# A change to a kernel

A Trainium2 kernel in raw Bass. Each change is traced through the code before it is run; then its result is given, and at the end why.

## The inputs

From the reference program:

~~~python
D_MODEL = 1024
BATCH = 1
SEQ = 1024
DEPTH = 2
DEC_BATCH = 8
DEC_SEQ = 1
PAST_LEN = 4096
PAGE_SIZE = 128
HEAD_DIM = 64
ROT_DIM = HEAD_DIM // 4
ROPE_THETA = 500000.0
DILATED_GROUPS = ((128, 1), (512, 4), (2048, 16))
N_GROUPS_A = len(DILATED_GROUPS)
N_HEADS_A = D_MODEL // HEAD_DIM
N_HEADS_B = D_MODEL // HEAD_DIM
N_KV_HEADS_B = 2
GQA_B = N_HEADS_B // N_KV_HEADS_B
WINDOW_B = 128
BLOCK_B = 128
D_FF = 2816
CONV_W = 3
N_MIXERS = 2
N_LAYERS_A = (DEPTH + 1) // 2
N_LAYERS_B = DEPTH // 2
ALPHA = (2.0 * DEPTH) ** 0.25
BETA = (8.0 * DEPTH) ** -0.25
LN_EPS = 1e-5
NEG_INF = -1e30
SCALE = 1.0 / math.sqrt(HEAD_DIM)
kernel_name = "hybrid_dilated_swa_sink_convffn_step"
~~~

The reference program's inputs, by name, type and shape:

~~~text
x_prompt: float32 [1, 1024, 1024]
x_sample: float32 [8, 1, 1024]
cache_a1: float32 [1, 8, 2, 128, 16, 64]
cache_a2: float32 [1, 8, 2, 512, 16, 64]
cache_a3: float32 [1, 8, 2, 2048, 16, 64]
cache_b: float32 [1, 8, 2, 128, 2, 64]
state_ffn: float32 [2, 8, 2, 2816]
w_qkv_a: float32 [1, 1024, 9216]
w_o_a: float32 [1, 1024, 1024]
w_qkv_b: float32 [1, 1024, 1280]
b_qkv_b: float32 [1, 1280]
sinks_b: float32 [1, 16]
w_o_b: float32 [1, 1024, 1024]
b_o_b: float32 [1, 1024]
w_up: float32 [2, 1024, 5632]
conv_w: float32 [2, 3, 2816]
conv_b: float32 [2, 2816]
w_down: float32 [2, 2816, 1024]
ln_g: float32 [2, 2, 1024]
ln_b: float32 [2, 2, 1024]
~~~

## The kernel

This version passes the check below. Parts that the changes do not touch are left out, as marked.

~~~python
import math
from contextlib import ExitStack
import numpy as np
import concourse.bass as bass
from concourse import mybir
F32 = mybir.dt.float32
F32R = mybir.dt.float32r
ALU = mybir.AluOpType
ACT = mybir.ActivationFunctionType
AX_X = mybir.AxisListType.X
P = 128
D = 1024
SEQ = 1024
NS = 8
T = SEQ + NS
# ... lines 16 to 25 left out
DFF = 2816
ALPHA = (2.0 * 2) ** 0.25
LN_EPS = 1e-5
SCALE = 1.0 / math.sqrt(HD)
# ... lines 30 to 33 left out
FT = DFF // P
CHUNKS = ((0, 352), (352, 352), (704, T - 704))
NCH = len(CHUNKS)
CW = 352
# ... lines 38 to 40 left out
def need(eng, sem, count):
    if isinstance(count, int) and count <= 0:
        return
    eng.wait_ge(sem, count)
def need_apart(eng, sem, count, steps):
    need(eng, sem, count)
    if not isinstance(count, int):
        eng.sem_inc(steps)
# ... lines 49 to 83 left out
def mixer_a(nc, x_hi, x_lo, dram, s_roll):
    ctx = ExitStack()
    sems = []
    with ctx:
        def sb(name, shape, dt=F32):
            return ctx.enter_context(nc.sbuf_tensor("a_" + name, shape, dt))
# ... lines 90 to 133 left out
        s_const, s_xin, s_xhi, s_xlo, s_sel = (sem(x) for x in ("const", "xin", "xhi", "xlo", "selr"))
# ... lines 135 to 177 left out
        def _(sp_e):
# ... lines 179 to 186 left out
            for dst, name in ((cos, "cos"), (sin, "sin"), (mask, "mask_a"), (mask3, "mask_c"), (ident, "ident")):
                sp_e.dma_start(dst[:, :], dram[name]).then_inc(s_const, 16)
            sp_e.dma_start(vt[0:16, 0:QT * P], dram["sel"]).then_inc(s_const, 16)
# ... lines 190 to 218 left out
            def body(it, k):
                m = Item(it, k)
                for t in range(9):
# ... lines 222 to 231 left out
                    if m.projects and t - 1 in (0, 1, 2, 5):
# ... lines 233 to 238 left out
                        else:
                            sp_e.dma_start(dram["q_s"][m.g1][span(m.p1(P), P), :],
                                           qp[:, s % 2, width - NS:width]).then_inc(kq_out[s % 2], 16)
# ... lines 242 to 255 left out
        def _(act):
            def split_w(par, count, chunks):
                act.wait_ge(w_in[par], count)
                need(act, s_gemm, chunks)
                act.copy(w_hi[:, par], raw[:, par]).then_inc(s_whi, 1)
            split_w(0, 16, 0)
            for i in range(KT):
                act.wait_ge(s_xin, 96 if i < 6 else 16 * (i + 1))
                act.copy(x_hi[:, i, :], o[:, (i % 6) // NG, i % NG, :]).then_inc(s_xhi, 1)
            def copy_stats(q):
                need(act, s_sttr, q)
                need(act, s_stout, q * 16 + (-16))
                act.copy(stT[:, :], fb_bank[0:96, 0:P]).then_inc(s_stcp, 1)
# ... lines 269 to 271 left out
            def body(it, k):
                m = Item(it, k)
                for t in range(9):
                    if m.attends and t < 8:
# ... lines 276 to 283 left out
                        if t < 2:
                            need(act, s_vtr, m.n(2, t + 1))
                            need(act, s_vlo, m.n(2, t))
                            act.copy(vraw[:, :], v_bank[:, :]).then_inc(s_vev, 1)
# ... lines 288 to 303 left out
                    if m.projects:
# ... lines 305 to 313 left out
                        if t < 3:
                            act.copy(ev[:, t % 2, 0:width], bank[:, 0:width]).then_inc(s_evac, 1)
# ... lines 316 to 333 left out
                    if m.attends and t < 8:
                        c0 = (1 - blocks_before(m.g, t)) * 2 * P
                        need(act, s_ptr, m.n(8, t + 1))
                        act.copy(pt_hi[:, c0:], pt_bank[:, c0:]).then_inc(s_pthi, 1)
# ... lines 338 to 341 left out
        def _(pool):
            def body(it, k):
                m = Item(it, k)
                for t in range(9):
# ... lines 346 to 353 left out
                    if m.projects and 1 <= t <= 6:
# ... lines 355 to 358 left out
                        if k == -1 and t == 1:
                            pool.wait_ge(s_const, 16 * 6)
                        pool.tensor_tensor(t2[:, 0:width], ev[:, s % 2, 0:width], cos[:, off:off + width],
                                           ALU.mult).then_inc(s_t2, 1)
# ... lines 363 to 366 left out
                        pool.tensor_tensor(qp[:, s % 2, 0:width], rot[:, 0:width], t2[:, 0:width],
                                           ALU.add).then_inc(s_qp, 1)
# ... lines 369 to 377 left out
        def _(dve):
# ... lines 379 to 387 left out
            dve.wait_ge(s_const, 16 * 6)
# ... lines 389 to 404 left out
            def factors(q):
                need(dve, s_mw, q)
                den = sr[:, 1]
                for g in range(NG):
                    last = dve.tensor_tensor(plain(dd[:, g, :], g), plain(mw[:, g, :], g), natural(den, g), ALU.mult)
                step(q, 2, last)
                step(q, 3, dve.tensor_tensor(mt[:, :], dd[:, 0, :], dd[:, 1, :], ALU.add))
                step(q, 4, dve.tensor_tensor(mt[:, :], mt[:, :], dd[:, 2, :], ALU.add))
                step(q, 5, dve.reciprocal(mt[:, :], mt[:, :]))
                for g in range(NG):
                    last = dve.tensor_tensor(fw[:, g, :], mw[:, g, :], mt[:, :], ALU.mult)
# ... lines 416 to 419 left out
            def merge_tile(q, par, j):
# ... lines 421 to 424 left out
                dve.tensor_tensor(fbm[:, :, :], fb_bank[:, 0:NG * P].rearrange("p (g t) -> p g t", g=NG),
                                  o[:, par, :, j * P:(j + 1) * P], ALU.mult).then_inc(s_fbm, 1)
                need(dve, s_fbm, q * 8 + (j + 1 - 8))
                dve.tensor_reduce(o[:, par, 0, j * P:(j + 1) * P], fbm[:, :, :].rearrange("p g t -> p t g"),
                                  op=ALU.add, axis=AX_X).then_inc(s_fbr, 1)
            def body(it, k):
                m = Item(it, k)
                for t in range(9):
                    if m.attends and t < 8:
                        w0 = (1 - blocks_before(m.g, t)) * P
                        for h in range(2):
# ... lines 436 to 440 left out
                            dve.tensor_tensor_reduce(out=sp[:, h, w0:], in0=s_bank[h][:, w0:2 * P], in1=mk,
                                                     scale=1.0, scalar=3.0e38, op0=ALU.add, op1=ALU.min,
# ... lines 443 to 449 left out
                    if m.projects and 1 <= t <= 6:
# ... lines 451 to 456 left out
                        dve.tensor_tensor(rot[:, 0:width], rot[:, 0:width], sin[:, off:off + width],
                                          ALU.mult).then_inc(s_t1, 1)
# ... lines 459 to 473 left out
        def _(pe):
# ... lines 475 to 484 left out
            def body(it, k):
                m = Item(it, k)
                for t in range(9):
                    if m.attends and t < 8:
# ... lines 489 to 495 left out
                        if t == 0 and k == 0:
                            pe.wait_ge(s_const, 16 * 6)
# ... lines 498 to 551 left out
                spread_factors(PAIRS, j)
UP_BLOCKS = 2 * FT
DOWN_PIECES = (8, 8, 6)
FFN_BLOCKS = UP_BLOCKS + KT * len(DOWN_PIECES)
# ... lines 556 to 562 stand in the diff
        slots += [(kind, c, m, j) for m in range(FT) for j, kind in enumerate("gu")]
        slots += [("d", c, m, j) for m in range(KT) for j in range(len(DOWN_PIECES))]
    return slots
def stage_of(kind, c):
# ... lines 567 to 577 stand in the diff
    final = layer == 1
    slots = trunk_slots()
    with ctx:
        def sb(name, shape, dt=F32):
            return ctx.enter_context(nc.sbuf_tensor(f"t{layer}_" + name, shape, dt))
        def sem(name):
            return semaphore(nc, f"t{layer}_" + name, sems)
        banks = [ctx.enter_context(nc.psum_tensor(f"t{layer}_bank{i}", [P, 512], F32)) for i in range(8)]
        g_bank, u_bank, z_bank, mean_bank, var_bank = banks[0:2], banks[2:4], banks[4:6], banks[6], banks[7]
        h_hi = sb("h_hi", [P, FT, CW], F32R)
        h_lo = sb("h_lo", [P, FT, CW], F32R)
        raw = sb("raw", [P, RING, KT * P])
# ... lines 590 to 597 stand in the diff
        gbuf = sb("gbuf", [P, 2, CW + 2])
        acc = sb("acc", [P, 2, CW])
        hist = sb("hist", [P, FT, 2])
        gtail = sb("gtail", [P, FT, 2 + NS])
        state = sb("state", [P, FT, 2, NS])
        taps = sb("taps", [P, FT, 4])
# ... lines 604 to 607 left out
        s_const, s_bias, s_ohi, s_olo, s_set = (sem(x) for x in ("const", "bias", "ohi", "olo", "set"))
# ... lines 609 to 612 left out
        s_ze, s_zx, s_z, s_add = (sem(x) for x in ("ze", "zx", "z", "add"))
        s_gev, s_hist, s_save, s_cv, s_conv, s_silu, s_mul, s_hhi, s_hlo = (
            sem(x) for x in ("gev", "hist", "save", "cv", "conv", "silu", "mul", "hhi", "hlo"))
        s_mean, s_zc, s_sq, s_red, s_var, s_sd, s_rstd, s_norm, s_xhi, s_y, s_ln, s_out = (
            sem(x) for x in ("mean", "zc", "sq", "red", "var", "sd", "rstd", "norm", "xhi", "y", "lnd", "out"))
        def unit(c, m):
            return FT * c + m
        def z_index(kind, c, m):
            return KT * stage_of(kind, c) + m
        def block_of(kind, c, m, j):
            if kind == "o":
                return KT * c + m
            base = NCH * KT + FFN_BLOCKS * c
            return base + (UP_BLOCKS + 3 * m + j if kind == "d" else 2 * m + j)
        def pieces(b):
# ... lines 628 to 637 stand in the diff
            n = CHUNKS[c][1]
            stage = (h_hi, h_lo)[half]
            a = 8 * (c % 2) + 4 * half
            return f32(stage[:, 16:20, 0:n]), h_hi[:, a:a + 4, 0:n], h_lo[:, a:a + 4, 0:n]
        def two(ap, k, n):
            return ap[:, 2 * k:2 * k + 2, 0:n]
# ... lines 644 to 646 left out
        def _(sp):
# ... lines 648 to 669 left out
            for b in range(1, N_BLOCKS):
                kind, c, m, j = slots[b]
                load_w(b)
                if b == 3:
                    for dst, name in ((state[:, :, :, :], "state"), (taps[:, :, :], "taps"), (ln[:, :, :, :], "ln")):
                        sp.dma_start(dst, dram[name][layer]).then_inc(s_const, 16)
                if kind == "o" and m == 5 and c + 1 < NCH:
                    load_o(c + 1, 0)
                    load_o(c + 1, 1)
                if stored(stage_of("d", c - 1)) and kind == "g" and m == 6:
                    store_y = c - 1
                    off, n = CHUNKS[store_y]
                    need(sp, s_y, KT * (NCH + store_y + 1))
                    sp.dma_start(dram["yT"].rearrange("(m p) t -> p m t", p=P)[:, :, off:off + n],
                                 z[:, (NCH + store_y) % 2, :, 0:n]).then_inc(s_out, 16)
            need(sp, s_save, NCH * FT)
            sp.dma_start(dram["gT"][layer], gtail[:, :, :]).then_inc(s_out, 16)
            if final:
                off, n = CHUNKS[NCH - 1]
                for k in range(KT // 2):
                    need(sp, s_y, KT * (N_STAGES - 1) + 2 * k + 2)
                    sp.dma_start(two(dram["yT"].rearrange("(m p) t -> p m t", p=P)[:, :, off:off + n], k, n),
                                 two(z[:, (N_STAGES - 1) % 2], k, n)).then_inc(s_out, 16)
            need(sp, s_out, 16 * (1 + NCH - 1 + KT // 2 if final else 1))
        @block.scalar
        def _(act):
            def split(b):
# ... lines 697 to 699 left out
                act.copy(w_hi[:, b % RING, cols], raw[:, b % RING, cols]).then_inc(s_whi, 1)
            def split_o(c, half):
                src, hi, _ = o_part(c, half)
                act.wait_ge(o_in[half], 16 * (c + 1))
                act.copy(hi, src).then_inc(s_ohi, 1)
# ... lines 705 to 716 stand in the diff
                act.activation(acc[:, m % 2, 0:n], acc[:, m % 2, 0:n], ACT.Silu).then_inc(s_silu, 1)
            def high_h(c, m):
                n = CHUNKS[c][1]
                act.wait_ge(s_mul, unit(c, m) + 1)
                act.copy(h_hi[:, m, 0:n], acc[:, m % 2, 0:n]).then_inc(s_hhi, 1)
            def gate_rows(b, c, m):
                n = CHUNKS[c][1]
                act.wait_ge(s_blk, b)
                need(act, s_conv, unit(c, m) - 1)
                need(act, s_save, unit(c, m) - 1)
                act.copy(gbuf[:, m % 2, 2:2 + n], g_bank[m % 2][:, 0:n]).then_inc(s_gev, 1)
            def squares(stage, k):
                n, zz = CHUNKS[stage % NCH][1], z[:, stage % 2]
                act.wait_ge(s_zc, 4 * stage + k + 1)
                if k == 0:
                    need(act, s_red, 4 * stage)
# ... lines 733 to 740 stand in the diff
                need(act, s_norm, 4 * stage)
                act.activation(rstd[:, 0:n], var_bank[:, 0:n], ACT.Sqrt, bias=eps[:, 0:1]).then_inc(s_sd, 1)
            def high_x(stage, k):
                (off, n), part = CHUNKS[stage % NCH], stage // NCH
                act.wait_ge(s_norm, 4 * stage + k + 1)
                for m in (2 * k, 2 * k + 1):
                    if stored(stage):
                        act.activation(z[:, stage % 2, m, 0:n], z[:, stage % 2, m, 0:n], ACT.Identity,
                                       scale=ln[:, part, 0, m:m + 1], bias=ln[:, part, 1, m:m + 1]).then_inc(s_y, 1)
# ... lines 750 to 764 stand in the diff
            split(1)
            act.wait_ge(s_bias, 16)
            for b in range(N_BLOCKS):
# ... lines 768 to 770 left out
                if tile_before(b):
                    evacuate_z(b, *tile_before(b))
                if kind == "o" and m == 6 and c + 1 < NCH:
# ... lines 774 to 781 left out
                if kind == "d" and m == 0 and j == 0:
                    silu(c, FT - 1)
                if kind == "d" and m == 0 and j == 1:
# ... lines 785 to 795 stand in the diff
            pool.memset(mean_w[:, :], 1.0 / D).then_inc(s_set, 1)
            pool.memset(eps[:, :], LN_EPS).then_inc(s_set, 1)
            def split(b):
# ... lines 799 to 802 left out
            def add_z(kind, c, m):
                if m == 0:
                    return
                stage = stage_of(kind, c)
                zi, n, zp = z_index(kind, c, m), CHUNKS[c][1], stage % 2
                pool.wait_ge(s_z, zi + 1)
                if m == 1:
                    need(pool, s_mean, stage)
                else:
                    pool.wait_ge(s_add, 7 * stage + m - 1)
                first = z[:, zp, 0, 0:n] if m == 1 else sums[:, 0:n]
                pool.tensor_tensor(sums[:, 0:n], first, z[:, zp, m, 0:n], ALU.add).then_inc(s_add, 1)
            def low_h(c, m):
                n = CHUNKS[c][1]
# ... lines 817 to 826 stand in the diff
            split(0)
            for b in range(N_BLOCKS):
# ... lines 829 to 836 stand in the diff
                    if c > 0:
                        pool.wait_ge(s_save, unit(c - 1, m) + 1)
                    need(pool, s_conv, unit(c, m) - 1)
                    pool.tensor_copy(gbuf[:, m % 2, 0:2], hist[:, m, :]).then_inc(s_hist, 1)
                if kind == "u":
                    n = CHUNKS[c][1]
                    pool.wait_ge(s_gev, unit(c, m) + 1)
                    pool.wait_ge(s_hist, unit(c, m) + 1)
                    if c < NCH - 1:
                        pool.tensor_copy(hist[:, m, :], gbuf[:, m % 2, n:n + 2]).then_inc(s_save, 1)
                    else:
                        pool.tensor_copy(gtail[:, m, :], gbuf[:, m % 2, n - NS:n + 2]).then_inc(s_save, 1)
                    if m > 0:
                        low_h(c, m - 1)
                if kind == "d" and m == 0 and j == 1:
# ... lines 852 to 862 stand in the diff
                cols = slice(0, pieces(b) * P)
                dve.wait_ge(s_whi, b + 1)
                dve.tensor_tensor(w_lo[:, b % RING, cols], raw[:, b % RING, cols],
# ... lines 866 to 868 left out
                dve.wait_ge(s_ohi, 2 * c + half + 1)
                dve.tensor_tensor(lo, src, f32(hi), ALU.subtract).then_inc(s_olo, 1)
            def residual(kind, c, m):
# ... lines 872 to 894 stand in the diff
                a = acc[:, mp, 0:k]
                dve.wait_ge(s_gev, unit(c, m) + 1)
                dve.wait_ge(s_hist, unit(c, m) + 1)
# ... lines 898 to 923 stand in the diff
                dve.wait_ge(s_silu, unit(c, m) + 1)
                dve.tensor_tensor(acc[:, mp, 0:n], acc[:, mp, 0:n], u_bank[mp][:, 0:n], ALU.mult).then_inc(s_mul, 1)
            def center(stage, k):
                n = CHUNKS[stage % NCH][1]
                zz = two(z[:, stage % 2], k, n)
                dve.wait_ge(s_mean, stage + 1)
                dve.tensor_tensor(zz, zz, mean_bank[:, 0:n].unsqueeze(1).broadcast_to((P, 2, n)),
                                  ALU.subtract).then_inc(s_zc, 1)
            def add_squares(stage, k):
# ... lines 933 to 939 stand in the diff
                dve.tensor_tensor(sums2[:, 0, 0:n], sums2[:, 0, 0:n], sums2[:, 1, 0:n], ALU.add).then_inc(s_red, 1)
            def inverse(stage):
                n = CHUNKS[stage % NCH][1]
                dve.wait_ge(s_sd, stage + 1)
                dve.reciprocal(rstd[:, 0:n], rstd[:, 0:n]).then_inc(s_rstd, 1)
            def scale(stage, k):
                n = CHUNKS[stage % NCH][1]
                zz = two(z[:, stage % 2], k, n)
                dve.wait_ge(s_rstd, stage + 1)
                dve.tensor_tensor(zz, zz, rstd[:, 0:n].unsqueeze(1).broadcast_to((P, 2, n)),
                                  ALU.mult).then_inc(s_norm, 1)
            def low_x(stage, k):
                off, n = CHUNKS[stage % NCH]
# ... lines 953 to 977 stand in the diff
            for b in range(N_BLOCKS):
# ... lines 979 to 986 stand in the diff
                if kind == "g" and m > 0:
                    gate(b, c, m - 1)
                if kind == "u":
                    convolve(c, m)
# ... lines 991 to 1002 stand in the diff
                kind, c, m, j = slots[b]
                off, n = CHUNKS[c]
                if kind == "o":
                    if m in (0, 4):
                        pe.wait_ge(s_olo, 2 * c + 2)
                    need(pe, s_ze, z_index(kind, c, m) - 1)
                    return z_bank[m % 2], h_hi[:, 8 * (c % 2):8 * (c % 2) + 8, 0:n], h_lo[:, 8 * (c % 2):8 * (c % 2) + 8, 0:n]
                if kind == "g":
                    if m == 0:
                        pe.wait_ge(s_ln, 4 * (c + 1))
                    need(pe, s_gev, unit(c, m) - 1)
                    return g_bank[m % 2], x_hi[:, :, off:off + n], x_lo[:, :, off:off + n]
                if kind == "u":
                    need(pe, s_mul, unit(c, m) - 1)
                    return u_bank[m % 2], x_hi[:, :, off:off + n], x_lo[:, :, off:off + n]
                k0, nk = KT * j, DOWN_PIECES[j]
                if m == 0:
                    pe.wait_ge(s_hlo, FT * c + k0 + nk)
                if j == 0:
                    need(pe, s_ze, z_index(kind, c, m) - 1)
                return z_bank[m % 2], h_hi[:, k0:k0 + nk, 0:n], h_lo[:, k0:k0 + nk, 0:n]
            def multiply(b):
# ... lines 1025 to 1027 left out
                pe.wait_ge(s_wlo[b % 2], b // 2 + 1)
                out, xh, xl = operands(b)
                for kt in range(nk):
                    cols = slice(kt * P, (kt + 1) * P)
# ... lines 1032 to 1055 stand in the diff
    with ctx:
        def sb(name, shape, dt=F32):
            return ctx.enter_context(nc.sbuf_tensor("b_" + name, shape, dt))
        def ps(name):
# ... lines 1060 to 1077 left out
        ev = sb("ev", [P, 2, CW])
        rot = sb("rot", [P, CW])
        t2 = sb("t2", [P, CW])
        qp = sb("qp", [P, 2, CW])
# ... lines 1082 to 1097 left out
        s_const, s_prep = sem("const"), sem("prep")
# ... lines 1099 to 1132 left out
        def steps(body):
# ... lines 1134 to 1138 left out
        def _(sp_e):
# ... lines 1140 to 1142 left out
            def store(r):
# ... lines 1144 to 1149 left out
                elif r % 3 == 2:
                    n = r // 3 - 2
                    sp_e.dma_start(dram["q_sb"][n * P:(n + 1) * P, :], qp[:, r % 2, width - NS:width]
# ... lines 1153 to 1158 left out
            for dst, name in ((cos, "cos"), (sin, "sin"), (mask, "mask_b"), (ident, "ident"), (bias, "bias_b")):
                sp_e.dma_start(dst[:, :], dram[name]).then_inc(s_const, 16)
            sp_e.dma_start(nsink[:, :], dram["sinks"].partition_broadcast(P)).then_inc(s_const, 16)
# ... lines 1162 to 1180 left out
            steps(body)
# ... lines 1182 to 1187 left out
        def _(act):
            def split(b):
                act.wait_ge(w_in[b % 2], 16 * (b // 2 + 1))
                need(act, s_gemm, 3 * (b - 1))
                act.copy(w_hi[:, b % 2], raw[:, b % 2]).then_inc(s_whi, 1)
            def evacuate(c):
# ... lines 1194 to 1196 left out
                if b == 2:
                    act.activation(vt[:, off:off + width], bank_of(c)[:, 0:width], ACT.Identity,
# ... lines 1199 to 1202 left out
                act.activation(ev[:, r % 2, 0:width], bank_of(c)[:, 0:width], ACT.Identity, bias=bias[:, b:b + 1],
                               scale=1.0 if b < 2 else -SCALE).then_inc(s_evac, 1)
            def high(r):
# ... lines 1206 to 1209 left out
                act.copy(dst, qp[:, r % 2, 0:n]).then_inc(s_rhi, 1)
            def high_probs(s):
                for i in range(2):
# ... lines 1213 to 1215 left out
                    act.copy(pt_hi[:, s % 2, i, c0:], pt_bank[i][:, c0:]).then_inc(s_pthi, 1)
            def evacuate_o(s):
# ... lines 1218 to 1221 left out
                for h in range(2):
                    rows = slice(64 * h, 64 * h + 64)
                    last = act.copy(o[rows, n % 2, 2 * j * P:2 * (j + 1) * P].rearrange("p (i q) -> p i q", i=2),
                                    pv_bank[rows, :].rearrange("p (i x q) -> p i x q", i=2, x=2)[:, :, h, :])
                last.then_inc(s_oev, 1)
            def exponentials(s):
                need(act, s_min, s + 1)
                for i in range(2):
                    w0 = first_key(s, i)
                    for h in range(2):
                        act.activation(sp[:, s % 3, i, h, w0:], sp[:, s % 3, i, h, w0:], ACT.Exp,
                                       bias=nm[:, s % 3, i, h:h + 1], scale=-1.0,
# ... lines 1234 to 1238 left out
            for b in range(3):
                split(b + 1)
                for ch in range(3):
                    evacuate(3 * b + ch)
                    if b < 2:
                        high(3 * b + ch)
# ... lines 1245 to 1247 left out
            for u in range(2):
                need(act, s_vtr, u + 1)
                need(act, s_vlo, 2 * u)
                act.copy(vraw[:, :, :, :].rearrange("p a b c -> p (a b c)"), pv_bank[:, :]).then_inc(s_vev, 1)
# ... lines 1252 to 1270 left out
        def _(pool):
            def rotate(r):
# ... lines 1273 to 1275 left out
                pool.tensor_tensor(t2[:, 0:width], ev[:, r % 2, 0:width], cos[:, off:off + width],
                                   ALU.mult).then_inc(s_t2, 1)
# ... lines 1278 to 1281 left out
                pool.tensor_tensor(qp[:, r % 2, 0:width], rot[:, 0:width], t2[:, 0:width], ALU.add).then_inc(s_qp, 1)
            def low(r):
# ... lines 1284 to 1290 left out
            pool.wait_ge(s_const, 16 * 6)
# ... lines 1292 to 1312 left out
        def _(dve):
# ... lines 1314 to 1317 left out
            def rotate(r):
# ... lines 1319 to 1324 left out
                dve.tensor_tensor(rot[:, 0:width], rot[:, 0:width], sin[:, off:off + width], ALU.mult).then_inc(s_t1, 1)
# ... lines 1326 to 1341 left out
            def invert(s):
                need(dve, s_probs, 4 * s + 4)
                need(dve, s_es, s + 1)
                dve.tensor_tensor(den[:, s % 3], den[:, s % 3], es[:, s % 3], ALU.add).then_inc(s_den, 1)
# ... lines 1346 to 1348 left out
                for i in range(2):
                    w0 = first_key(s, i)
                    for h in range(2):
                        dve.tensor_scalar(sp[:, s % 3, i, h, w0:], sp[:, s % 3, i, h, w0:],
                                          rden[:, s % 3, i, h:h + 1], None, ALU.mult).then_inc(s_normed, 1)
# ... lines 1354 to 1359 left out
            dve.wait_ge(s_const, 16 * 6)
            dve.tensor_scalar(nsink[:, :], nsink[:, :], -1.0, None, ALU.mult)
            dve.tensor_scalar(bias[:, 3:], bias[:, 3:], -SCALE, None, ALU.mult).then_inc(s_prep, 1)
# ... lines 1363 to 1385 left out
        def _(pe):
# ... lines 1387 to 1441 left out
            pe.wait_ge(s_const, 16 * 6)
# ... lines 1443 to 1461 left out
def decode(nc, dram, layer):
# ... lines 1463 to 1466 left out
    with ctx:
        def sb(name, shape, dt=F32):
            return ctx.enter_context(nc.sbuf_tensor(f"d{layer}_" + name, shape, dt))
        def sem(name):
            return semaphore(nc, f"d{layer}_" + name, sems)
        banks = [ctx.enter_context(nc.psum_tensor(f"d{layer}_bank{i}", [P, 512], F32)) for i in range(8)]
# ... lines 1473 to 1504 left out
        s_min, s_new, s_exp, s_es, s_norm, s_tr, s_pts, s_pv, s_om, s_dn, s_fin, s_ot, s_out = (
            sem(x) for x in ("min", "new", "exp", "es", "norm", "tr", "pts", "pv", "om", "dn", "fin", "ot", "out"))
# ... lines 1507 to 1512 left out
        def _(sp):
# ... lines 1514 to 1533 left out
            for i, (g, b) in enumerate(units):
                need(sp, s_sc, i - RING + 1)
                sp.dma_start(kb[:, i % RING, :, 0:KEYS], dram[f"k_dec{layer}"][g * NS + b]).then_inc(k_in[i % RING], 16)
# ... lines 1537 to 1555 left out
        def _(act):
# ... lines 1557 to 1563 left out
            for half in range(2):
                for g in range(ng):
                    act.wait_ge(s_tr, half * ng + g + 1)
                    act.copy(pts[:, half, g, :], banks[2 + (half * ng + g) % 2][:, 0:P]).then_inc(s_pts, 1)
        @block.vector
        def _(dve):
# ... lines 1570 to 1596 left out
            for half in range(2):
# ... lines 1598 to 1603 left out
                dve.tensor_scalar(probs[:, half, :], probs[:, half, :], den[:, col], None, ALU.mult).then_inc(s_norm, 1)
# ... lines 1605 to 1763 left out
    ins = shape_constants()
# ... lines 1765 to 1788 left out
    ins["taps"] = np.stack([feature_tiles(np.concatenate([conv_w[i], conv_b[i][None]])) for i in range(2)])
    ins["state"] = np.stack([feature_tiles(state_ffn[i].transpose(1, 0, 2)) for i in range(2)])
# ... lines 1791 to 1798 left out
def kernel(**inputs):
    import concourse.bacc as bacc
    from concourse.bass_utils import run_bass_kernel_spmd
    ins = lay_out(**{k: np.asarray(v) for k, v in inputs.items()})
# ... lines 1803 to 1809 left out
    for g, (win, dil) in enumerate(GROUPS):
# ... lines 1811 to 1814 left out
        new = np.stack([r["kT"][g][:, SEQ:].T, r["vT"][g][:, SEQ:].T], 1)[:, :, None]
# ... lines 1816 to 1818 left out
    new = np.stack([r["kT_b"][:, SEQ:].T, r["vT_b"][:, SEQ:].T], 1)[:, :, None]
# ... lines 1820 to 1824 left out
~~~

## The check

Each version is built for the chip and then run in the instruction-level simulator with its race detector on. The run must end, and the outputs must be finite and agree with the reference within bounds. A version can fail by a data race, a semaphore race, a deadlock, NaN or inf, wrong values, a read of memory that it has not written, or a refusal by the build. The simulator fills memory that was never written with NaN and refuses most reads of bytes that still belong to an earlier tile.

## Change 1, to the kernel above

~~~diff
--- before.py
+++ after.py
@@ -556,7 +556,7 @@
 N_BLOCKS = NCH * (KT + FFN_BLOCKS)
 N_STAGES = 2 * NCH
 RING = 3
-LN_STEPS = 9
+RES_LAG = (0, 0, 2, 0, 0, 0)
 def trunk_slots():
     slots = [("o", c, m, 0) for c in range(NCH) for m in range(KT)]
     for c in range(NCH):
@@ -567,11 +567,23 @@
     return c if kind == "o" else NCH + c
 def stage_end(stage):
     return KT * (stage + 1) if stage < NCH else NCH * KT + FFN_BLOCKS * (stage - NCH + 1)
+NORM = [("mean", 0, 0), ("center", 0, 0), ("square", 0, 0)]
+NORM += [x for k in (1, 2, 3) for x in (("center", k, k), ("square", k, k), ("add", k, k + 1))]
+NORM += [("fold", 0, 5), ("var", 0, 6), ("dev", 0, 6), ("inverse", 0, 6)]
+NORM += [x for k in range(4) for x in (("scale", k, 7 + k), ("high", k, 7 + k), ("affine", k, 8 + k), ("low", k, 9 + k))]
+NORM.sort(key=lambda x: x[2])
+def norm_block(stage, what, at):
+    end = stage_end(stage)
+    if what == "mean":
+        return end + 2 + (5 if stage == 2 else 0)
+    if stage < NCH:
+        return (end + 2, 24, 38)[stage] + at
+    return end + 2 + 2 * at
 def norm_steps(b):
-    for stage in range(N_STAGES):
-        step = b - stage_end(stage)
-        if stage < N_STAGES - 1 and 0 <= step < LN_STEPS:
-            yield stage, step
+    for stage in range(N_STAGES - 1):
+        for what, k, at in NORM:
+            if norm_block(stage, what, at) == b:
+                yield stage, what, k
 def trunk(nc, x_hi, x_lo, dram, layer):
     ctx = ExitStack()
     sems = []
@@ -590,8 +602,8 @@
         w_hi = sb("w_hi", [P, RING, KT * P], F32R)
         w_lo = sb("w_lo", [P, RING, KT * P], F32R)
         z = sb("z", [P, 2, KT, CW])
-        zt = sb("zt", [P, 2, CW])
-        sq = sb("sq", [P, 2, 2, CW])
+        zt = sb("zt", [P, 4, CW])
+        sq = sb("sq", [P, 2, CW])
         sums = sb("sums", [P, CW])
         sums2 = sb("sums2", [P, 2, CW])
         rstd = sb("rstd", [P, CW])
@@ -628,10 +640,15 @@
             kind, c, m, j = slots[b]
             return DOWN_PIECES[j] if kind == "d" else KT
         def tile_before(b):
-            if b == 0:
+            if b <= 0:
                 return None
             kind, c, m, j = slots[b - 1]
             return (kind, c, m) if kind == "o" or (kind == "d" and j == 2) else None
+        def tile_due(b):
+            for lag in (0, 2):
+                tile = tile_before(b - lag)
+                if tile and RES_LAG[stage_of(*tile[:2])] == lag:
+                    yield tile
         def stored(stage):
             return final and stage >= NCH
         def o_part(c, half):
@@ -705,12 +722,12 @@
             def evacuate_z(b, kind, c, m):
                 zi, n = z_index(kind, c, m), CHUNKS[c][1]
                 need(act, s_blk, b)
-                need(act, s_zx, zi - 1)
+                need(act, s_zx, zi - 3)
                 if kind == "o":
-                    act.activation(zt[:, m % 2, 0:n], z_bank[m % 2][:, 0:n], ACT.Identity,
+                    act.activation(zt[:, m % 4, 0:n], z_bank[m % 2][:, 0:n], ACT.Identity,
                                    bias=bias[:, m:m + 1]).then_inc(s_ze, 1)
                 else:
-                    act.copy(zt[:, m % 2, 0:n], z_bank[m % 2][:, 0:n]).then_inc(s_ze, 1)
+                    act.copy(zt[:, m % 4, 0:n], z_bank[m % 2][:, 0:n]).then_inc(s_ze, 1)
             def silu(c, m):
                 n = CHUNKS[c][1]
                 act.wait_ge(s_conv, unit(c, m) + 1)
@@ -733,8 +750,8 @@
                     need(act, s_var, stage)
                     act.activation(sums2[:, :, 0:n], two(zz, k, n), ACT.Square).then_inc(s_sq, 1)
                 else:
-                    need(act, s_red, 4 * stage + k - 2)
-                    act.activation(sq[:, k % 2, :, 0:n], two(zz, k, n), ACT.Square).then_inc(s_sq, 1)
+                    need(act, s_red, 4 * stage + k - 1)
+                    act.activation(sq[:, :, 0:n], two(zz, k, n), ACT.Square).then_inc(s_sq, 1)
             def deviation(stage):
                 n = CHUNKS[stage % NCH][1]
                 act.wait_ge(s_var, stage + 1)
@@ -750,15 +767,13 @@
                     else:
                         act.activation(x_hi[:, m, off:off + n], z[:, stage % 2, m, 0:n], ACT.Identity,
                                        scale=ln[:, part, 0, m:m + 1], bias=ln[:, part, 1, m:m + 1]).then_inc(s_xhi, 1)
-            def norm(stage, step):
-                if step in (1, 2):
-                    squares(stage, 2 * step - 2)
-                    squares(stage, 2 * step - 1)
-                if step == 4:
+            def norm(stage, what, k):
+                if what == "square":
+                    squares(stage, k)
+                if what == "dev":
                     deviation(stage)
-                if step in (5, 6):
-                    high_x(stage, 2 * step - 10)
-                    high_x(stage, 2 * step - 9)
+                if what == "high":
+                    high_x(stage, k)
             split_o(0, 0)
             split(0)
             split_o(0, 1)
@@ -785,11 +800,11 @@
                     high_h(c, FT - 1)
                 if b == 8:
                     act.wait_ge(s_const, 48)
-                for stage, step in norm_steps(b):
-                    norm(stage, step)
+                for stage, what, k in norm_steps(b):
+                    norm(stage, what, k)
             evacuate_z(N_BLOCKS, "d", NCH - 1, KT - 1)
-            for step in range(LN_STEPS):
-                norm(N_STAGES - 1, step)
+            for what, k, at in NORM:
+                norm(N_STAGES - 1, what, k)
         @block.gpsimd
         def _(pool):
             pool.memset(hist[:, :, :], 0.0).then_inc(s_set, 1)
@@ -817,10 +832,10 @@
                 pool.wait_ge(s_hhi, unit(c, m) + 1)
                 pool.tensor_tensor(h_lo[:, m, 0:n], acc[:, m % 2, 0:n], f32(h_hi[:, m, 0:n]),
                                    ALU.subtract).then_inc(s_hlo, 1)
-            def norm(stage, step):
+            def norm(stage, what, k):
                 n, zp, part = CHUNKS[stage % NCH][1], stage % 2, stage // NCH
-                if step in (6, 7) and not stored(stage):
-                    for m in range(4 * step - 24, 4 * step - 20):
+                if what == "affine" and not stored(stage):
+                    for m in (2 * k, 2 * k + 1):
                         pool.wait_ge(s_xhi, KT * stage + m + 1)
                         pool.tensor_scalar(z[:, zp, m, 0:n], z[:, zp, m, 0:n], ln[:, part, 0, m:m + 1],
                                            ln[:, part, 1, m:m + 1], ALU.mult, ALU.add).then_inc(s_y, 1)
@@ -829,8 +844,8 @@
                 kind, c, m, j = slots[b]
                 if b % 2 == 0 and b + 2 < N_BLOCKS:
                     split(b + 2)
-                if tile_before(b):
-                    add_z(*tile_before(b))
+                for tile in tile_due(b):
+                    add_z(*tile)
                 if kind == "g":
                     if c == 0 and m == 0:
                         pool.wait_ge(s_set, 1)
@@ -852,11 +867,11 @@
                     low_h(c, FT - 1)
                 if b == 8:
                     pool.wait_ge(s_const, 48)
-                for stage, step in norm_steps(b):
-                    norm(stage, step)
+                for stage, what, k in norm_steps(b):
+                    norm(stage, what, k)
             add_z("d", NCH - 1, KT - 1)
-            for step in range(LN_STEPS):
-                norm(N_STAGES - 1, step)
+            for what, k, at in NORM:
+                norm(N_STAGES - 1, what, k)
         @block.vector
         def _(dve):
             def split(b):
@@ -872,23 +887,22 @@
                 zi, (off, n) = z_index(kind, c, m), CHUNKS[c]
                 stage = stage_of(kind, c)
                 dst = z[:, stage % 2, m, 0:n]
-                if m == 0 and stage >= 2:
+                if m % 2 == 0 and stage >= 2:
                     if stored(stage - 2):
                         dve.wait_ge(s_out, 16 * (stage - 2 - NCH + 1))
                     else:
-                        dve.wait_ge(s_ln, 4 * (stage - 1))
+                        dve.wait_ge(s_ln, 4 * (stage - 2) + m // 2 + 1)
                 dve.wait_ge(s_ze, zi + 1)
                 dve.scalar_tensor_tensor(out=dst, in0=f32(x_hi[:, m, off:off + n]), scalar=ALPHA,
-                                         in1=zt[:, m % 2, 0:n], op0=ALU.mult, op1=ALU.add).then_inc(s_zx, 1)
+                                         in1=zt[:, m % 4, 0:n], op0=ALU.mult, op1=ALU.add).then_inc(s_zx, 1)
                 dve.wait_ge(s_zx, zi + 1)
                 dve.scalar_tensor_tensor(out=dst, in0=f32(x_lo[:, m, off:off + n]), scalar=ALPHA,
                                          in1=dst, op0=ALU.mult, op1=ALU.add).then_inc(s_z, 1)
             def tap(m, i):
                 return taps[:, m, i:i + 1]
             def chain(c, m, i, ins):
-                steps = 2 if c < NCH - 1 else 3
                 ins.then_inc(s_cv, 1)
-                dve.wait_ge(s_cv, m * steps + (2 * FT * c + i + 1))
+                dve.wait_ge(s_cv, 3 + 2 * unit(c, m) + i + 1)
             def convolve(c, m):
                 n, mp = CHUNKS[c][1], m % 2
                 k = n if c < NCH - 1 else n - NS
@@ -898,26 +912,14 @@
                 need(dve, s_hlo, unit(c, m) - 1)
                 ins = dve.tensor_scalar(a, gbuf[:, mp, 0:k], tap(m, 0), tap(m, 3), ALU.mult, ALU.add)
                 if c == NCH - 1:
-                    s = acc[:, mp, k:n]
-                    ins = dve.tensor_scalar(s, state[:, m, 0, :], tap(m, 0), tap(m, 3), ALU.mult, ALU.add)
-                    chain(c, m, 0, ins)
-                    ins = dve.scalar_tensor_tensor(out=s, in0=state[:, m, 1, :], scalar=tap(m, 1), in1=s,
-                                                   op0=ALU.mult, op1=ALU.add)
-                    chain(c, m, 1, ins)
-                    dve.scalar_tensor_tensor(out=a, in0=gbuf[:, mp, 1:1 + k], scalar=tap(m, 1), in1=a,
-                                             op0=ALU.mult, op1=ALU.add)
-                    ins = dve.scalar_tensor_tensor(out=s, in0=gbuf[:, mp, 2 + k:2 + n], scalar=tap(m, 2), in1=s,
-                                                   op0=ALU.mult, op1=ALU.add)
-                    chain(c, m, 2, ins)
-                    dve.scalar_tensor_tensor(out=a, in0=gbuf[:, mp, 2:2 + k], scalar=tap(m, 2), in1=a,
-                                             op0=ALU.mult, op1=ALU.add).then_inc(s_conv, 1)
-                else:
-                    chain(c, m, 0, ins)
-                    ins = dve.scalar_tensor_tensor(out=a, in0=gbuf[:, mp, 1:1 + k], scalar=tap(m, 1), in1=a,
-                                                   op0=ALU.mult, op1=ALU.add)
-                    chain(c, m, 1, ins)
-                    dve.scalar_tensor_tensor(out=a, in0=gbuf[:, mp, 2:2 + k], scalar=tap(m, 2), in1=a,
-                                             op0=ALU.mult, op1=ALU.add).then_inc(s_conv, 1)
+                    ins = dve.scalar_tensor_tensor(out=acc[:, mp, k:n], in0=gbuf[:, mp, 2 + k:2 + n], scalar=tap(m, 2),
+                                                   in1=state[:, m, 0, :], op0=ALU.mult, op1=ALU.add)
+                chain(c, m, 0, ins)
+                ins = dve.scalar_tensor_tensor(out=a, in0=gbuf[:, mp, 1:1 + k], scalar=tap(m, 1), in1=a,
+                                               op0=ALU.mult, op1=ALU.add)
+                chain(c, m, 1, ins)
+                dve.scalar_tensor_tensor(out=a, in0=gbuf[:, mp, 2:2 + k], scalar=tap(m, 2), in1=a,
+                                         op0=ALU.mult, op1=ALU.add).then_inc(s_conv, 1)
             def gate(b, c, m):
                 n, mp = CHUNKS[c][1], m % 2
                 dve.wait_ge(s_blk, b)
@@ -933,7 +935,7 @@
                 n = CHUNKS[stage % NCH][1]
                 dve.wait_ge(s_sq, 4 * stage + k + 1)
                 need(dve, s_red, 4 * stage + k - 1)
-                dve.tensor_tensor(sums2[:, :, 0:n], sums2[:, :, 0:n], sq[:, k % 2, :, 0:n], ALU.add).then_inc(s_red, 1)
+                dve.tensor_tensor(sums2[:, :, 0:n], sums2[:, :, 0:n], sq[:, :, 0:n], ALU.add).then_inc(s_red, 1)
             def fold_squares(stage):
                 n = CHUNKS[stage % NCH][1]
                 dve.wait_ge(s_red, 4 * stage + 3)
@@ -953,25 +955,30 @@
                 dve.wait_ge(s_y, KT * stage + 2 * k + 2)
                 dve.tensor_tensor(two(x_lo[:, :, off:off + n], k, n), two(z[:, stage % 2], k, n),
                                   f32(two(x_hi[:, :, off:off + n], k, n)), ALU.subtract).then_inc(s_ln, 1)
-            def norm(stage, step):
-                if step in (1, 2):
-                    center(stage, 2 * step - 2)
-                    center(stage, 2 * step - 1)
-                if step in (2, 3):
-                    if step == 2:
-                        add_squares(stage, 1)
-                    else:
-                        add_squares(stage, 2)
-                        add_squares(stage, 3)
-                        fold_squares(stage)
-                if step == 4:
+            def norm(stage, what, k):
+                if what == "center":
+                    center(stage, k)
+                if what == "add":
+                    add_squares(stage, k)
+                if what == "fold":
+                    fold_squares(stage)
+                if what == "inverse":
                     inverse(stage)
-                if step in (5, 6):
-                    scale(stage, 2 * step - 10)
-                    scale(stage, 2 * step - 9)
-                if step in (7, 8) and not stored(stage):
-                    low_x(stage, 2 * step - 14)
-                    low_x(stage, 2 * step - 13)
+                if what == "scale":
+                    scale(stage, k)
+                if what == "low" and not stored(stage):
+                    low_x(stage, k)
+            def sample_rows():
+                taps_of = lambda i: taps[:, :, i].unsqueeze(2).broadcast_to((P, FT, NS))
+                old, new = state[:, :, 0, :], state[:, :, 1, :]
+                dve.wait_ge(s_const, 48)
+                dve.tensor_tensor(old, old, taps_of(0), ALU.mult).then_inc(s_cv, 1)
+                dve.wait_ge(s_cv, 1)
+                dve.tensor_tensor(old, old, taps_of(3), ALU.add)
+                dve.tensor_tensor(new, new, taps_of(1), ALU.mult).then_inc(s_cv, 1)
+                dve.wait_ge(s_cv, 2)
+                dve.tensor_tensor(old, old, new, ALU.add).then_inc(s_cv, 1)
+                dve.wait_ge(s_cv, 3)
             split_o(0, 0)
             split_o(0, 1)
             split(1)
@@ -979,8 +986,6 @@
                 kind, c, m, j = slots[b]
                 if b % 2 == 1 and b + 2 < N_BLOCKS:
                     split(b + 2)
-                if tile_before(b):
-                    residual(*tile_before(b))
                 if kind == "o" and m == 6 and c + 1 < NCH:
                     split_o(c + 1, 0)
                     split_o(c + 1, 1)
@@ -991,12 +996,14 @@
                 if kind == "d" and m == 0 and j == 0:
                     gate(b, c, FT - 1)
                 if b == 8:
-                    dve.wait_ge(s_const, 48)
-                for stage, step in norm_steps(b):
-                    norm(stage, step)
+                    sample_rows()
+                for stage, what, k in norm_steps(b):
+                    norm(stage, what, k)
+                for tile in tile_due(b):
+                    residual(*tile)
             residual("d", NCH - 1, KT - 1)
-            for step in range(LN_STEPS):
-                norm(N_STAGES - 1, step)
+            for what, k, at in NORM:
+                norm(N_STAGES - 1, what, k)
         @block.tensor
         def _(pe):
             def operands(b):
@@ -1032,24 +1039,24 @@
                     last = product(pe, out[:, 0:n], w_hi[:, wp, cols], w_lo[:, wp, cols], xh[:, kt], xl[:, kt],
                                    first and kt == 0, last_block and kt == nk - 1)
                 last.then_inc(s_blk, 1)
-            def norm(stage, step):
+            def norm(stage, what):
                 n = CHUNKS[stage % NCH][1]
-                if step == 1:
+                if what == "mean":
                     if stage == 0:
                         pe.wait_ge(s_set, 3)
                     pe.wait_ge(s_add, 7 * (stage + 1))
                     need(pe, s_zc, 4 * stage)
                     pe.matmul(mean_bank[:, 0:n], mean_w[:, :], sums[:, 0:n], start=True, stop=True).then_inc(s_mean, 1)
-                if step == 4:
+                if what == "var":
                     pe.wait_ge(s_red, 4 * (stage + 1))
                     need(pe, s_sd, stage)
                     pe.matmul(var_bank[:, 0:n], mean_w[:, :], sums2[:, 0, 0:n], start=True, stop=True).then_inc(s_var, 1)
             for b in range(N_BLOCKS):
-                for stage, step in norm_steps(b):
-                    norm(stage, step)
+                for stage, what, k in norm_steps(b):
+                    norm(stage, what)
                 multiply(b)
-            for step in range(LN_STEPS):
-                norm(N_STAGES - 1, step)
+            for what, k, at in NORM:
+                norm(N_STAGES - 1, what)
 def mixer_b(nc, x_hi, x_lo, dram):
     ctx = ExitStack()
     sems = []
~~~

### Trace

1. The hunks in the diff's order.
 - Constants: `LN_STEPS` gives way to `RES_LAG = (0, 0, 2, 0, 0, 0)`.
 - `NORM`, `norm_block`, `norm_steps`: the layer norm of each stage is spread over other block indices.
 - `zt` goes from 2 to 4 slots, and `sq` from two buffers to one.
 - `tile_due`: stage 2's residuals and sums come two blocks later.
 - ACT: `evacuate_z` uses `m % 4` and waits `zi - 3`; `squares` uses the single `sq` and waits `k - 1`; `norm` goes by name.
 - Pool: `affine` runs per pair, and `add_z` goes through `tile_due`.
 - DVE: `residual` waits on `s_ln` per pair; `chain` and `convolve` count `s_cv` anew; `sample_rows` rewrites `state`; the residual moves after the norm.
 - PE: `mean` and `var` go by name, and the tail loops go over `NORM`.

2. Numbers. KT = 8, FT = 22, NCH = 3 and FFN_BLOCKS = 44 + 24 = 68, so N_BLOCKS = 24 + 204 = 228. `stage_end` gives 8, 16, 24, 92, 160, 228.
 - Stage 0: mean at 10, the rest at 10 + at (10 to 22).
 - Stage 1: mean at 18, the rest at 24 to 36.
 - Stage 2: mean at 24 + 2 + 5 = 31, the rest at 38 to 50.
 - Stage 3: mean at 94, the rest at 94 + 2·at (94 to 118).
 - Stage 4: 162 to 186. Stage 5 runs in the tail.

3. `zt` slots. The write of tile zi takes slot m % 4, last used by tile zi − 4, whose read ends with `s_zx` at zi − 3. ACT has `need(act, s_zx, zi - 3)`, which matches. With lag 2, the residual of tile zi − 4 is due two blocks before ACT needs it, so no cycle forms there.

4. Single `sq`. Square k overwrites what add k − 1 reads. That add brings `s_red` to 4·stage + k − 1, exactly the new wait. For k = 1 the count is 4·stage, the previous fold. In the DVE order, add 1 (at 2) precedes center 2 (at 2), so square 2 is fed. Closed.

5. Does stage 2's residual overwrite `z[:, 0]` while stage 0 uses it? Tiles m = 0, 2, 4, 6 are due at 19, 21, 23, 25 and wait for `s_ln` at 1, 2, 3, 4. `low` of stage 0 stands at 19, 20, 21, 22, and DVE runs `norm` before `residual` within a block. Each `low` waits for `s_y` from the affine, which waits for `s_xhi`, so every reader is behind the wait. The odd m shares its pair's wait. Stages 3 and 4 wait on counts from blocks 33 to 36 and 47 to 50, long past.

6. Does `mean` keep its bank and `sums`? Stage 1's mean at 18 needs `s_zc` at 4, made by centers at 10 to 13. Stage 2's mean at 31 needs `s_zc` at 8, made at 24 to 27, and `s_add` at 21, due by 26. Stage 2's first add (block 20) has `need(pool, s_mean, stage)` with 2, met at 18. PE's `g` blocks wait for `s_ln` at 4 (block 24; made by 22) and 8 (block 92; made by 36). Closed.

7. `s_cv`. `sample_rows` leaves it at 3 in block 8, and each convolve adds two. `chain` waits 3 + 2·unit + i + 1: 4 and 5 for unit 0; 3 + 2·65 + 2 = 135 for the last, against 3 + 2·66 = 135. The algebra `state0·tap0 + tap3 + state1·tap1`, then plus `gbuf·tap2`, matches the removed lines. In the last chunk the first `tensor_scalar` carries no increment, but a later DVE instruction does; the Trainium skill's PSUM page states that the VectorE queue is strict FIFO. The taps view is [P, FT, 1] broadcast to [P, FT, NS], and all operands are SBUF from partition 0. `taps` and `state` are loaded behind `dve.wait_ge(s_const, 48)`. Closed.

8. Which unchanged waits depend on norm timing? SP has one in its weight loop, active in layer 1:
 `if stored(stage_of("d", c - 1)) and kind == "g" and m == 6:` followed by `need(sp, s_y, KT * (NCH + store_y + 1))`.
 For c = 0, stage 2 is not stored. For c = 1, store_y = 0, the block is 24 + 68 + 2·6 = 104, and the count is 8·4 = 32. Stages 0 to 2 give 24 through Pool's affine; stage 3 must give all eight from ACT's `high_x`, whose stored branch increments `s_y`.

9. When does ACT make them? `("high", 3, 10)` for stage 3 stands at 94 + 20 = 114. Before the change, `step in (5, 6)` put the last pair at 92 + 6 = 98, below 104. Now the wait stands ten blocks earlier in the weight stream than the work that meets it.

10. Can the engines reach block 114 while SP stands at 104? SP calls `load_w(b)` in order with b the loop's own index, so 104 is the last block loaded before the wait. The body of `load_w` is left out; with RING = 3 raw slots, a lead of a few blocks would not cover ten. DVE at b = 103 runs `split(105)`, which has `dve.wait_ge(s_whi, b + 1)` and needs ACT's copy of `raw` for block 105. ACT's wait inside `split` is left out, but the copy needs that load.
 Without it `s_wlo` for 105 never rises, and PE stands at `pe.wait_ge(s_wlo[b % 2], b // 2 + 1)` in `multiply(105)`. DVE has not reached `inverse`, at block 94 + 12 = 106, so `s_rstd` stays at 3, no `scale` of stage 3 runs, and ACT's `high_x` finds no `s_norm`.

11. Is another source of `s_y` possible? Pool's affine is skipped for stored stages, and ACT's `high_x` is the only other increment printed. At 104 `s_y` is 24 and needs 32. The cycle is: SP waits on `s_y`, `s_y` on `scale`, `scale` on `inverse` after `split(105)`, and that on SP's load of 105. No timing opens it. Chunk 2 would repeat it: SP at 172 wants 40, made at 182.

12. Does anything fail earlier? Layer 0 has `final` false, so this store is absent; steps 3 to 7 found no race in it. The same holds for layer 1 up to block 104. In both layers, stage 3's intervals (affine at 8 + k, low at 9 + k, doubled) keep the order of producers and consumers.

13. Weighing. The new slots, counters and residual waits hold. The stretched schedule of stage 3 against the unchanged output store on SP closes a cycle that is certain on every schedule in layer 1. The forecast is that the run stops with SP waiting for `s_y` at 32 and the other engines waiting for weights.

Verdict before the run: it deadlocks (chance of passing: 4 in 100).

### Result

The version deadlocked.

~~~text
DeadlockException: Deadlock detected!
simulate(): machine quiescent with 6 timeline(s) still parked — deadlock:
  Core 0: ACT waits for SP, SP waits for ACT.
  The program has branches, so an instruction said to be still to come may never run.
  Core 0: ACT is stuck at I-32516 (EventSemaphore, just before kernel.py:717): t1_w_in0 (Sem108) is 560 and must be >= 576. SP I-31534 (DMACopy, kernel.py:682) would add 16, but comes 1 instruction after I-31532, where SP is stuck; 40 more instructions would add to it.
  Core 0: SP is stuck at I-31532 (DMACopy, kernel.py:700): t1_y (Sem137) is 24 and must be >= 32. ACT I-32561 (Activation, kernel.py:765) would add 1, but comes 28 instructions after I-32516, where ACT is stuck; 23 more instructions would add to it.
  Core 0: DVE is stuck at I-34914 (TensorTensor, kernel.py:880): t1_whi (Sem111) is 105 and must be >= 106. ACT I-32517 (TensorCopy, kernel.py:717) would add 1, but comes 1 instruction after I-32516, where ACT is stuck; 122 more instructions would add to it.
  Core 0: PE is stuck at I-38324 (EventSemaphore, just before kernel.py:63): t1_wlo_dve (Sem114) is 52 and must be >= 53. DVE I-34914 (TensorTensor, kernel.py:880) would add 1, but DVE is stuck at it; 61 more instructions would add to it.
  Core 0: PL is stuck at I-33755 (EventSemaphore, just before kernel.py:861): t1_gev (Sem119) is 27 and must be >= 28. ACT I-32521 (TensorCopy, kernel.py:744) would add 1, but comes 3 instructions after I-32516, where ACT is stuck; 38 more instructions would add to it.
~~~

## Trying a fix

Steps 8 to 11 found this cycle: SP is stuck with `t1_y` at 24 against 32 in block 104, and ACT with `t1_w_in0` at 560 against 576, block 105's load. The store must follow the loads that `high` in block 114 needs; chunk 2 likewise.

~~~diff
--- before.py
+++ after.py
@@ -694,5 +694,5 @@
                     load_o(c + 1, 0)
                     load_o(c + 1, 1)
-                if stored(stage_of("d", c - 1)) and kind == "g" and m == 6:
+                if stored(stage_of("d", c - 1)) and kind == "g" and m == 14:
                     store_y = c - 1
                     off, n = CHUNKS[store_y]
~~~

The stores move to blocks 120 and 188, while the last `high` stands at 114 and 182. ACT's block 103 waits for load 105, so blocks 114 and 182 likely need loads only to 116 and 184, all issued before the waits. Stage 5's residuals, beyond block 204, still wait for `s_out` at 16, and every total is unchanged. The remaining risk is a fault in layer 1 past block 104, which the deadlock hid. Chance of passing: 88 in 100.

The patched version passed the check.

The pass shows that the cycle is gone on SP, in chunks 1 and 2 alike; it covers the simulator, as the patched version was not run on a chip. The patch cures the order: every wait for `s_y` stays, and the spread norm is kept. Eight tiles of `m` are sixteen blocks, as `g` and `u` alternate, so stage 3's store stands sixteen blocks nearer to stage 5's reuse of `z[:, 1]`. The forecast's loads to 116 and 184 rest on left-out lines, as its "likely" says.

## Why change 1 failed

The rule comes from the code: SP's in-order stream may not wait for work that needs its own later loads. Before the change the last `high_x` of stage 3 stood at block 98, so the same line at block 104 waited for work already fed. `return end + 2 + 2 * at` took that protection away. A chip would hang too (not run): the Trainium skill's page on debugging hangs lists unsatisfiable semaphore waits as a cause.

The trace in hindsight. The trace's forecast of a deadlock was right, and steps 8 to 11 decided it.

Step 13 is loose in "the other engines waiting for weights": Pool is parked on `t1_gev`, 27 of 28, so it waits for ACT's gate copy. Step 10 rested on left-out lines, `load_w` and the head of ACT's `split`, and said so; the message bears out that ACT lacks the load of block 105.

In step 7, FIFO order and a later instruction's increment were cited for the increment-free `tensor_scalar`. The Trainium skill's VectorE page says that a semaphore or one intervening DVE instruction removes the stale same-engine read, and the last chunk has an intervening instruction whose increment is awaited.

Step 12 names `affine` and `low` of stage 3 for both layers, but in layer 1 `stored(stage)` skips them, as step 11 says of the affine.

To carry over. When a change moves work to later blocks of a shared schedule, recompute the block of each unchanged wait on that work, above all in a queue that also loads the weights the work needs.
